# A change to a kernel

A Trainium2 kernel in raw Bass. Each change is traced through the code before it is run; then its result is given, and at the end why.

## The inputs

From the reference program:

~~~python
D_MODEL = 1024
BATCH = 1
SEQ = 2048
DEPTH = 1
DEC_BATCH = 1
DEC_SEQ = 32
PAST_LEN = 1024
CHUNK = 64
D_MIX = 2 * D_MODEL
N_MIX_GROUPS = 4
D_GROUP = D_MIX // N_MIX_GROUPS
CONV_W = 4
LRU_BLOCK = 64
LRU_BLOCKS = D_GROUP // LRU_BLOCK
LRU_C = 8.0
RWKV_HEAD = 64
RWKV_HEADS = D_GROUP // RWKV_HEAD
RWKV_RANK_W = 64
RWKV_RANK_A = 64
RWKV_SHIFT_W = 3 * D_GROUP + RWKV_RANK_W + RWKV_RANK_A
RWKV_DECAY_SCALE = 0.6065306597126334
RWKV_LN_EPS = 64e-5
SSD_HEAD = 64
SSD_HEADS = D_GROUP // SSD_HEAD
SSD_STATE = 64
SSD_GROUPS = 2
SSD_CONV_CH = D_GROUP + 2 * SSD_GROUPS * SSD_STATE
HGRN_HEADS = 8
HGRN_DK = D_GROUP // HGRN_HEADS
HGRN_DV = D_GROUP // HGRN_HEADS
MEM_LEN = 256
MEM_HEADS = 4
MEM_HEAD_DIM = D_MODEL // MEM_HEADS
NORM_EPS = 1e-6
SPLITS = (D_GROUP, D_GROUP, RWKV_SHIFT_W, D_GROUP, SSD_CONV_CH, SSD_HEADS, D_GROUP, D_GROUP, D_GROUP, D_GROUP, D_GROUP)
D_IN_PROJ = 8 * D_GROUP + RWKV_SHIFT_W + SSD_CONV_CH + SSD_HEADS
~~~

The reference program's inputs, by name, type and shape:

~~~text
x_prompt: float32 [1, 2048, 1024]
x_sample: float32 [1, 32, 1024]
state_lru_conv: float32 [1, 1, 3, 512]
state_lru_h: float32 [1, 1, 512]
state_rwkv_shift: float32 [1, 1, 1664]
state_rwkv_wkv: float32 [1, 1, 8, 64, 64]
state_ssd_conv: float32 [1, 1, 3, 768]
state_ssd_h: float32 [1, 1, 8, 64, 64]
state_hgrn_s: float32 [1, 1, 8, 64, 64]
cache_mem_k: float32 [1, 1, 256, 4, 256]
cache_mem_v: float32 [1, 1, 256, 4, 256]
mem_prompt: float32 [1, 256, 1024]
g_pre: float32 [1, 1024]
g_post: float32 [1, 1024]
g_pre_x: float32 [1, 1024]
g_post_x: float32 [1, 1024]
w_in: float32 [1, 1024, 6536]
w_out: float32 [1, 2048, 1024]
lru_conv_w: float32 [1, 4, 512]
lru_conv_b: float32 [1, 512]
lru_w_r: float32 [1, 8, 64, 64]
lru_b_r: float32 [1, 512]
lru_w_i: float32 [1, 8, 64, 64]
lru_b_i: float32 [1, 512]
lru_lambda: float32 [1, 512]
rwkv_mu: float32 [1, 1664]
rwkv_w0: float32 [1, 512]
rwkv_w_up: float32 [1, 64, 512]
rwkv_a0: float32 [1, 512]
rwkv_a_up: float32 [1, 64, 512]
rwkv_k_k: float32 [1, 512]
rwkv_k_a: float32 [1, 512]
rwkv_r_k: float32 [1, 8, 64]
rwkv_ln_g: float32 [1, 512]
rwkv_ln_b: float32 [1, 512]
ssd_conv_w: float32 [1, 4, 768]
ssd_conv_b: float32 [1, 768]
ssd_dt_bias: float32 [1, 8]
ssd_a_log: float32 [1, 8]
ssd_d: float32 [1, 8]
ssd_norm_g: float32 [1, 512]
hgrn_lb_logits: float32 [1, 512]
hgrn_norm_g: float32 [1, 512]
mem_g: float32 [1, 1024]
mem_w_q: float32 [1, 1024, 1024]
mem_w_k: float32 [1, 1024, 1024]
mem_w_v: float32 [1, 1024, 1024]
mem_w_o: float32 [1, 1024, 1024]
~~~

## The kernel

This version passes the check below. Parts that the changes do not touch are left out, as marked.

~~~python
from contextlib import ExitStack
import concourse.bass as bass
from concourse import mybir
F32 = mybir.dt.float32
F32R = mybir.dt.float32r
ALU = mybir.AluOpType
ACT = mybir.ActivationFunctionType
AX_X = mybir.AxisListType.X
P = 128
BANK = 512
D_MODEL = 1024
D_GROUP = 512
CONV_W = 4
HALO = CONV_W - 1
HEADS = 8
# ... lines 16 to 47 left out
    def at(self, name, ago=0):
        return self.sem, self.base + (self.index[name] - ago * len(self.names))
# ... lines 50 to 940 left out
                pe.wait_ge(dt_vec, 3)
                pe.matmul(ps[:, 7, 0:TD * HEADS].rearrange("p (t h) -> p t h", h=HEADS), triu, dt_out[:, :, 1, :],
                          start=True, stop=True).then_inc(dt_summed, 1)
            def rwkv_up(m):
                q, g = m // GROUPS, m % GROUPS
                if m == 0:
                    pe.wait_ge(up_w_in, 32)
                    pe.wait_ge(lru_tanh, 2 * LRU_ITEMS)
                pe.wait_ge(wl_tanh, GROUPS)
                at_least(pe, rw_tanh, 2 * m)
                for k, half in enumerate((slice(0, 64), slice(64, 128))):
                    last = pe.matmul(ps[:, 5 + k, 0:N], up_w[half, q * P:(q + 1) * P], rw_lora[half, g * N:(g + 1) * N], start=True, stop=True)
                last.then_inc(rw_up, 1)
            def rwkv_norm(m):
                if m == 0:
                    pe.wait_ge(headones_made, 1)
                pe.wait_ge(rw_square, m + 1)
                at_least(pe, rw_root, 2 * m)
                pe.matmul(ps[:, 7, 0:N], headones[:, :], rw_kk[:, :], start=True, stop=True).then_inc(rw_norm, 1)
            UNROLLED = R_UNIT + 4 * 4
            pe.wait_ge(lead_made, 2)
            g = 0
            for t in range(NT + 1):
                turn(t)
                tiles = min(NT, ((g + 1) * N - 1) // P) + 1
                if t >= min(NT, tiles + 1):
                    if g == 0:
                        pe.wait_ge(w_split_made, 1)
                    pe.wait_ge(high_made, tiles)
                    pe.wait_ge(h_split, tiles)
                    early_group(g)
                    g += 1
            assert g == GROUPS
            pe.wait_ge(lru_w_in, 16 * len(lru_blocks))
            for u in range(UNROLLED):
                pe.wait_ge(w_split_made, u + 1)
                for g in range(GROUPS):
                    if u:
                        group(u, u % 2, g)
                    for stage, m in lru_stages(u, g):
                        if stage == 0:
                            lru_gates(m)
                    for stage, m in rwkv_stages(u, g):
                        if stage == 0:
                            rwkv_up(m)
                        else:
                            rwkv_norm(m)
                if u == 1:
                    turn_dt()
                if u == 3:
                    sum_dt()
            with pe.Fori(UNROLLED // 2, UNITS // 2) as i:
                for j in range(2):
                    pe.wait_ge(w_split_made, 2 * i + j + 1)
                    for g in range(GROUPS):
                        group(2 * i + j, j, g)
    return used
STEPS = {
    'mixp': {
        'pe': [
            'tu2_0', 'tu2_1', 'keys', 'q4_0', 'q4_1', 'bonus', 'tu4_0', 'tu4_1', 'h_att', 'q8_0', 'q8_1',
            'h_keys', 'tu8_0', 'tu8_1', 'q16_0', 'q16_1', 'tu16_0', 'tu16_1', 'q32_0', 'q32_1', 'tu32_0',
            'tu32_1', 'h_kv', 'rhs0', 'sa0', 'kv0', 'rhs1', 'sa1', 'y_rwkv0', 'kv1', 'h_out', 'y_rwkv', 'yd_ms',
            'yb_mean', 'yb_var',
        ],
        'vector': [
            'qi4_0_0', 'qi4_1_0', 'b_key0', 'bonus_v', 'qi8_0_0', 'qi8_1_0', 'att_own0', 'att_0', 'att',
            'qi16_0_0', 'qi16_1_0', 'qi32_0_0', 'qi32_1_0', 'rhs0_0', 'h_smid0', 'h_decay0', 'h_state0',
            'sa0_0', 'wkv_sum0', 'wkv0', 'h_smid1', 'h_decay1', 'h_states', 'rhs1_0', 'sa1_0', 'wkv_sum1',
            'wkv1', 'yb_centred', 'yb_normed', 'yd_normed', 'yb_bonus',
        ],
        'vector_last': [
            'y_hgrn', 'y_rwkv',
        ],
        'scalar': [
            'tu2_0_0', 'tu2_1_0', 'v_tok0', 'k_key0', 'tu4_0_0', 'tu4_1_0', 'hk_key0', 'hv_tok0', 'tu8_0_0',
            'tu8_1_0', 'tu16_0_0', 'tu16_1_0', 'tu32_0_0', 'tu32_1_0', 'yd_square', 'yd_copy', 'yb_copy',
            'yd_ln', 'yd_rms', 'yb_square', 'yb_ln', 'yb_rstd',
        ],
        'pool': [
# ... lines 1021 to 1027 stand in the diff
            'd_x', 'yc_inter', 'yc_intra', 'yc_sum', 'yc', 'ssd_decay0', 'ssd_decay1', 'ssd_state', 'mt_pt',
            't_off0', 't0', 'qi2_0_0', 'qi2_1_0', 'nt_qt', 'y_ssd',
        ],
        'scalar_front': [
            'seg_exp', 'd_last_exp', 'e_acs0', 'e_acs1', 'tot0', 'tot1', 'b_tok', 'yc_square', 'yc_ln',
            'yc_rms',
        ],
        'pool_front': [
            'yc_gain', 'lev2_0', 'u_off0', 'u00', 'lev4_0', 'lev8_0', 'lev16_0', 'lev32_0',
        ],
    },
    'attp': {
        'pe_mix': [
            'mix',
        ],
        'pe_att': [
            'hx_turned', 'scores', 'p_turned', 'att',
        ],
        'vec_mix': [
            'mix_gain', 'x1', 'hx',
        ],
        'vec_att': [
            'max', 'neg_max', 'inverse', 'probs', 'att_gain', 'out',
        ],
        'act_mix': [
            'mix_root_squares', 'mix_root_ln', 'mix_root', 'x1_root_squares', 'x1_root_ln', 'x1_root',
        ],
        'act_att': [
            'hxT', 'exp0', 'exp1', 'exp2', 'exp3', 'pT', 'att_root_squares', 'att_root_ln', 'att_root',
        ],
    },
}
def make_masks(nc, ctx, L, tag):
    def sb(name, shape):
        return ctx.enter_context(nc.sbuf_tensor(f"{tag}_{name}", shape, F32))
    c = {
        "ident": sb("ident", [P, P]),
        "ones": sb("ones", [P, P]),
        "headones": sb("headones", [P, P]),
        "headmean": sb("headmean", [P, P]),
        "triu": sb("triu", [P, P]),
        "causal": sb("causal", [P, 2, L]),
        "subcausal": sb("subcausal", [P, L]),
        "eye": sb("eye", [P, L]),
    }
    levels = []
    n = 1
    while n < L:
        levels.append(n)
        n *= 2
    for n in levels:
        c[f"up{n}"] = sb(f"up{n}", [P, L])
    c["low1"] = sb("low1", [P, L])
    c["levels"] = levels
    return c
def fill_masks(pool, link, c, L):
    half = [slice(0, 64), slice(64, 128)]
    link(pool.memset(c["ones"][:, :], 1.0 / 512))
    link(pool.memset(c["headones"][:, :], 0.0))
    link(pool.memset(c["headmean"][:, :], 0.0))
    for a in half:
        link(pool.memset(c["headones"][a, a], 1.0))
        link(pool.memset(c["headmean"][a, a], 1.0 / 64))
    link(pool.memset(c["triu"][:, :], 1.0))
    link(pool.affine_select(out=c["triu"][:, :], in_=c["triu"][:, :], compare_op=ALU.is_ge,
                            fill=0.0, base=0, pattern=[[1, P]], channel_multiplier=-1))
    link(pool.memset(c["causal"][:, :, :], 1.0))
    link(pool.memset(c["subcausal"][:, :], 1.0))
    link(pool.memset(c["eye"][:, :], 0.0))
    link(pool.memset(c["low1"][:, :], 0.0))
    for n in c["levels"]:
        link(pool.memset(c[f"up{n}"][:, :], 0.0))
        v = c[f"up{n}"][:, :].rearrange("p (b r) -> p b r", r=2 * n)
        link(pool.memset(v[:, :, n:2 * n], 1.0))
    v = c["low1"][:, :].rearrange("p (b r) -> p b r", r=2)
    link(pool.memset(v[:, :, 0:1], 1.0))
    for a in half:
        for k, base in ((0, -1), (1, 0)):
            v = c["causal"][a, k, :]
            link(pool.affine_select(out=v, in_=v, compare_op=ALU.is_ge, fill=0.0, base=base,
# ... lines 1108 to 1173 left out
def mixer_pass(nc, tag, T, TS, TT, L, pc, h_ends, r_ends, dts, yt, constants, states_out, ahead, ahead_in, top, gate_io0,
# ... lines 1175 to 1177 left out
    rows = [slice(0, P)]
    halves = [slice(0, 64), slice(64, 128)]
    hrows = [slice(0, L), slice(64, 64 + L)]
    with ExitStack() as ctx:
# ... lines 1182 to 1207 left out
        cb = sb("cb", [P, 2, TT])
# ... lines 1209 to 1276 left out
        v_f = Steps(sem("vector_front_steps"), "vector_front", table)
        a_f = Steps(sem("scalar_front_steps"), "scalar_front", table)
        g_f = Steps(sem("pool_front_steps"), "pool_front", table)
        front_steps = (pe_f, v_f, a_f, g_f)
# ... lines 1281 to 1284 left out
        def valid(more):
            return slice(0, TT if more else TS)
        assert NCH == 2 and TT == P and L == HEAD and len(rows) == 1
# ... lines 1288 to 1322 left out
        def _(sync):
# ... lines 1324 to 1363 left out
            def store(i, j):
                v_l.iteration(i)
                sync.wait_ge(*v_l.at("y_rwkv"))
                sync.wait_ge(*v_f.before())
# ... lines 1368 to 1434 left out
        def _(pool):
# ... lines 1436 to 1449 left out
            def level(n):
                for r in rows:
                    mul(g_f, both(lev[n], r), both(mt_pt[:, :, :, 0:L], r), bc(c[f"up{n}"][r, :], 1, NCH * PAIRS), f"lev{n}_{r.start}")
            def head_first():
                pool.wait_ge(*v_f.at("mt_pt"))
                level(2)
                for r in rows:
                    mul(g_f, uinv[r], mt_pt[r, :, :, 0:L], bc(bc(c["up1"][r, :], 1, PAIRS), 1, NCH), f"u_off{r.start}")
                for r in rows:
# ... lines 1459 to 1479 left out
            def body(j, n, more, now, coming):
                pool.wait_ge(*v_s.at("bonus_v"))
                mul(g_s, bv[:, :, :], bv[:, :, :], bc(kvec[:, 1, :], 2, TT), "bonus_bias", ALU.add)
                if more:
                    front_gain()
                pool.wait_ge(*a_s.at("yd_copy"))
                w = valid(more)
                mul(g_s, yd[:, :, w], yd[:, :, w], bc(gains[:, 1, :], 2, w.stop), "yd_gain")
                if more:
# ... lines 1489 to 1491 left out
                if more:
# ... lines 1493 to 1497 left out
        def _(act):
            load_ln_and_exp(nc, act)
            def memory(first, count):
                for n in range(first, first + count):
                    name, k, half = units[n]
                    src = ps[:, UNIT_BANKS[n % 2], :]
                    of = lambda x: x.rearrange("p (k t) -> p k t", t=P)
                    act.wait_ge(filled, n + 1)
                    if name == "memT":
                        for c in range(4 * half, 4 * half + 4):
                            last = act.activation(memT[:, c, k * P:(k + 1) * P], of(src)[:, c % 4, :], ACT.Identity, scale=mem_gain[0][:, c:c + 1])
                    elif name == "kvT":
                        a, m = k
                        last = act.activation(kvT[:, a, 4 * half:4 * half + 4, m * P:(m + 1) * P], of(src), ACT.Copy)
                    elif name == "wqT":
                        last = act.activation(wqT[k % 2][:, 4 * half:4 * half + 4, :], of(src), ACT.Copy)
                    else:
                        o = staged.index((name, k))
                        if o < 2:
                            act.wait_ge(filled, first_of("kv", (0, 0)))
                        else:
                            act.wait_ge(staged_out[o % 2], 16 * (o // 2))
                        dst = stage[:, o % 2, half * BANK:(half + 1) * BANK]
                        if name == "kv":
                            last = act.activation(dst, src, ACT.Identity, scale=mem_rstd[:, k[1]:k[1] + 1])
                        elif name == "qk":
                            last = act.activation(dst, src, ACT.Identity, scale=mem_gain[1][:, k:k + 1])
                        else:
                            last = act.activation(dst, src, ACT.Copy)
                    last.then_inc(emptied, 1)
                    if name in ("kv", "qk", "vo") and half:
                        act.wait_ge(emptied, n + 1)
                        dst = folded[0][k, :, :] if name == "qk" else folded[1][k, :, :] if name == "vo" else \
                            mem_out[k[0]][0, 0].rearrange("(m p) h d -> p m (h d)", p=P)[:, k[1], :]
                        act.dma_start(dst, stage[:, o % 2, :]).then_inc(staged_out[o % 2], 16)
            act.wait_ge(mem_in, 48)
            memory(0, 4)
# ... lines 1535 to 1553 left out
            def front_ssd():
                act.wait_ge(*v_f.at("seg_clamped"))
                f(seg[0:TT, :, :], seg[0:TT, :, :], ACT.Exp, "seg_exp")
                act.wait_ge(*v_f.at("d_last"))
# ... lines 1558 to 1563 left out
            def front_b_tok():
                act.wait_ge(*pe_f.at("x_tok"))
                f(b_tok[0:TT, :], ps[0:TT, 0, 0:P], ACT.Copy, "b_tok")
            def front_square():
                act.wait_ge(*v_f.at("yc"))
                f(yc2[:, :, :], yc[:, :, :], ACT.Square, "yc_square")
            def front_norm_ln():
                act.wait_ge(*pe_f.at("yc_ms"))
# ... lines 1572 to 1575 left out
            def front():
                memory(4, 4)
                act.wait_ge(constants.made, 1)
                front_ssd()
                memory(8, 2)
                front_b_tok()
                memory(10, 5)
                front_square()
                memory(15, 1)
                front_norm_ln()
                front_norm_exp()
                memory(16, len(units) - 16)
            def body(j, n, more, now, coming):
                def level(m):
                    first = 1 if m == c["levels"][-1] else 0
                    for k in range(NCH):
                        act.wait_ge(*pe_s.at(f"tu{m}_{k}"))
                        for r in rows:
# ... lines 1594 to 1597 left out
                for r in rows:
# ... lines 1599 to 1602 left out
                for r in rows:
# ... lines 1604 to 1607 left out
                if more:
# ... lines 1609 to 1611 left out
                if more:
                    front_b_tok()
                    front_square()
                w = valid(more)
# ... lines 1616 to 1618 left out
                if more:
# ... lines 1620 to 1637 left out
        def _(pe):
# ... lines 1639 to 1651 left out
            def memory(first, count):
                for n in range(first, first + count):
                    name, k, half = units[n]
                    bank = UNIT_BANKS[n % 2]
                    four = lambda t: ps[:, bank, (t % 4) * P:(t % 4 + 1) * P]
                    ts = range(4 * half, 4 * half + 4)
                    cols = slice(half * BANK, (half + 1) * BANK)
                    if n >= 2:
                        pe.wait_ge(emptied, n - 1)
                    if name == "memT":
                        pe.wait_ge(mem_in, 48)
                        for t in ts:
                            last = pe.transpose(four(t), stage[:, k, t * P:(t + 1) * P], ident[:, :])
                    elif name == "kv":
                        a, m = k
                        pe.wait_ge(emptied, first_of("kv", (0, 0)))
                        for t in range(KT):
                            pe.wait_ge(slot_in[t], 16 * (a + 1))
                            last = mm(ps[:, bank, :], memT[:, t, m * P:(m + 1) * P], ring[:, t, cols], t == 0, t == KT - 1)
                            if m == MT - 1 and half and t < KT - 1:
                                last.then_inc(slots_read, 1)
                    elif name == "kvT":
                        a, m = k
                        pe.wait_ge(emptied, unit_at["kv", k, half] + 1)
                        for t in ts:
                            last = pe.transpose(four(t), stage[:, staged.index(("kv", k)) % 2, t * P:(t + 1) * P], ident[:, :])
                    elif name == "wqT":
                        pe.wait_ge(slot_in[k], 16 * 3)
                        for t in ts:
                            last = pe.transpose(four(t), ring[:, k, t * P:(t + 1) * P], ident[:, :])
                    elif name == "qk":
                        pe.wait_ge(emptied, max(unit_at["wqT", k, half], unit_at["kvT", (0, MT - 1), half]) + 1)
                        for h in range(2 * half, 2 * half + 2):
                            for d in range(2):
                                last = mm(ps[:, bank, (h % 2) * MEM_LEN:(h % 2 + 1) * MEM_LEN],
                                          wqT[k % 2][:, 2 * h + d, :], kvT[:, 0, 2 * h + d, :], d == 0, d == 1)
                    else:
                        pe.wait_ge(emptied, unit_at["kvT", (1, MT - 1), 1] + 1)
                        for d in range(2):
                            t = 2 * (k // MT) + d
                            pe.wait_ge(slot_in[t], 16 * 4)
                            last = mm(ps[:, bank, :], kvT[:, 1, t, (k % MT) * P:(k % MT + 1) * P], ring[:, t, cols], d == 0, d == 1)
                    last.then_inc(filled, 1)
            def front_sums(j, prev):
                if prev:
                    pe.wait_ge(*v_s.at("att"))
                    pe.wait_ge(*a_s.at(f"hk_key{rows[-1].start}"))
                for h in range(HEADS):
                    row = dt_in[j][0:TT, 1, h:h + 1].broadcast_to([TT, P])
                    last = mm(tile_of(3 + h // 4)[:, h % 4, :], row, c["triu"][0:TT, 0:TT])
                last.then_inc(*pe_f.did("sums"))
            def front_cb(j):
                pe.wait_ge(*v_f.at("seg"))
                mm(ps[0:TT, 0, 0:TT], xbc[j][halves[0], 4, :], xbc[j][halves[0], 5, :]).then_inc(*pe_f.did("cb0"))
                pe.wait_ge(*pe_f.last())
                mm(ps[0:TT, 0, TT:2 * TT], xbc[j][halves[1], 4, :], xbc[j][halves[1], 5, :]).then_inc(*pe_f.did("cb"))
            def front_x_tok(j, prev):
                if prev:
                    pe.wait_ge(*a_s.at(f"hv_tok{rows[-1].start}"))
                pe.wait_ge(*v_f.at("cb"))
                for t in range(4):
                    pe.transpose(ps[0:TT, 5, t * P:(t + 1) * P], xbc[j][:, t, :], ident[:, :])
                pe.transpose(ps[0:TT, 0, 0:P], xbc[j][:, 4, :], ident[:, :]).then_inc(*pe_f.did("x_tok"))
            def front_ssd(j, state):
                ssd_h = state[1]
                pe.wait_ge(*v_f.at("x_dd"))
                pe.wait_ge(*a_f.at("b_tok"))
                for h in range(HEADS):
                    mm(tile_of(3)[halves[h % 2], h // 2, :], x_dt[0:TT, h, :], seg[0:TT, h, :])
                for h in range(4):
                    last = mm(tile_of(4)[halves[h % 2], h // 2, :], ssd_h[halves[0], h, :], xbc[j][halves[0], 5, :])
                last.then_inc(*pe_f.did("ssd_inter0"))
                pe.wait_ge(*pe_f.last())
                for h in range(4, HEADS):
                    mm(tile_of(4)[halves[h % 2], h // 2, :], ssd_h[halves[1], h - 4, :], xbc[j][halves[1], 5, :])
                for g in range(2):
                    last = mm(ps[halves[g], 5, 0:4 * HEAD], b_tok[0:TT, halves[g]],
                              x_dd[0:TT, 4 * g:4 * g + 4, :].rearrange("p h v -> p (h v)"))
                last.then_inc(*pe_f.did("ssd"))
            def front_norm():
                pe.wait_ge(*a_f.at("yc_square"))
                for t in range(4):
                    last = mm(ps[:, 0, 0:TT], c["ones"][:, :], yc2[:, t, :], t == 0, t == 3)
                last.then_inc(*pe_f.did("yc_ms"))
            def front():
                pe.wait_ge(constants.ident_made, 1)
                memory(0, 8)
                pe.wait_ge(constants.made, 1)
                pe.wait_ge(constants.loaded, 16 * len(constants.loads))
                turn_states(lambda k: constants.turn[:, k, :, :], 3)
                pe.wait_ge(states_set, 1)
                in_ready(pe, 0, 0)
                front_sums(0, False)
                memory(8, 1)
                front_cb(0)
                memory(9, 1)
                front_x_tok(0, False)
                memory(10, 3)
                front_ssd(0, prompt)
                memory(13, 3)
                front_norm()
# ... lines 1753 to 1761 stand in the diff
                for k in range(NCH):
                    for h in range(HEADS):
                        hh, q = h % 2, h // 2
                        last = mm(ps[hrows[hh], o, (k * PAIRS + q) * width:(k * PAIRS + q + 1) * width],
                                  left(hh, q, k), right(hh, q, k))
                return last
            def chan(x):
                return lambda hh, q, k: chunk(x[halves[hh], q, :], k)
            def turn(bank, x):
                for q in range(PAIRS):
                    last = pe.transpose(ps[:, bank, q * TT:(q + 1) * TT], x[:, q, :], ident[:, :])
                return last
            def toks(x):
                return lambda hh, q, k: x[hrows[hh], k, q, :]
            def scores(bank, left, j):
                for k in range(NCH):
                    for h in range(HEADS):
                        hh, q = h % 2, h // 2
                        last = mm(ps[hrows[hh], bank + k, q * 2 * L:(q + 1) * 2 * L].rearrange("p (a t) -> p a t", a=2),
                                  chunk(left[halves[hh], q, :], k), chunk(kr[j][halves[hh], q, :, :], k))
                return last
            def of_chunk(bank, at, left, right, k):
                for h in range(HEADS):
                    hh, q = h % 2, h // 2
                    last = mm(ps[hrows[hh], bank + k, at + q * L:at + (q + 1) * L],
                              left[hrows[hh], k, q, :], right[hrows[hh], k, q, :])
                return last
            def head_scores(j):
                pe.wait_ge(*v_f.at("ssd_state"))
                scores(5, bneg[j], j).then_inc(*pe_f.did("mt"))
                by_head(4, lambda hh, q, k: chunk(kr[j][halves[hh], q, 0, :], k), chan(bneg[j]), L).then_inc(*pe_f.did("n_off"))
            def head_level():
                pe.wait_ge(*g_f.at(f"lev2_{rows[-1].start}"))
                pe.wait_ge(*v_f.at("t0"))
                for k in range(NCH):
                    of_chunk(6, 0, lev[2], tinv, k).then_inc(*pe_f.did(f"q2_{k}"))
            def head_nt(j):
                pe.wait_ge(*a_f.at("yc_ln"))
                scores(3, khat[j], j).then_inc(*pe_f.did("nt"))
            def body(j, n, more, state, coming):
                jn, nn = next_of(j, n)
                wkv = state[0]
                def q_level(m):
                    for k in range(NCH):
                        pe.wait_ge(*a_s.at(f"tu{m // 2}_{k}_{rows[-1].start}"))
                        pe.wait_ge(*g_f.at(f"lev{m}_{rows[-1].start}", 1))
                        of_chunk(6, 0, lev[m], tinv, k).then_inc(*pe_s.did(f"q{m}_{k}"))
                def tu_level(m):
                    for k in range(NCH):
                        if m == 2:
                            pe.wait_ge(*v_f.at(f"qi2_{k}_{rows[-1].start}", 1))
                            if k:
                                pe.wait_ge(*a_s.before())
                        else:
                            pe.wait_ge(*v_s.at(f"qi{m}_{k}_{rows[-1].start}"))
                        if m != c["levels"][-1]:
                            of_chunk(1, 0, uinv, qi, k)
                        of_chunk(1, 4 * L, qi, uinv, k).then_inc(*pe_s.did(f"tu{m}_{k}"))
                pe.wait_ge(*g_f.at(f"u0{rows[-1].start}", 1))
                tu_level(2)
                pe.wait_ge(*v_f.at("nt_qt", 1))
                turn(3, rv[j])
                turn(4, bneg[j])
                turn(5, khat[j]).then_inc(*pe_s.did("keys"))
                q_level(4)
                mm(ps[:, 0, 0:4 * TT], c["headones"][:, :], flat(rk[j])).then_inc(*pe_s.did("bonus"))
                tu_level(4)
                pe.wait_ge(*v_s.at("bonus_v"))
                pe.wait_ge(*a_s.at(f"k_key{rows[-1].start}"))
                ready(pe, j, n)
                last = by_head(0, chan(hk[j]), chan(hq[j]), L)
                if NSUB == 2:
                    for k in range(NCH):
                        for h in range(HEADS):
                            hh, q = h % 2, h // 2
                            o = ps[64 * hh:64 * hh + SUB, 3, (k * PAIRS + q) * SUB:(k * PAIRS + q + 1) * SUB]
                            last = mm(o, hk[j][halves[hh], q, k * L:k * L + SUB], hq2[j][halves[hh], q, k * L + SUB:(k + 1) * L])
                last.then_inc(*pe_s.did("h_att"))
                q_level(8)
                pe.wait_ge(*v_s.at(f"b_key{rows[-1].start}"))
                turn(4, hk2[j])
                turn(5, hv[j]).then_inc(*pe_s.did("h_keys"))
                tu_level(8)
                if more:
                    in_ready(pe, jn, nn)
                    front_sums(jn, True)
                else:
                    pe.wait_ge(*v_s.at("att"))
                    pe.wait_ge(*a_s.at(f"hk_key{rows[-1].start}"))
                    turn_states(lambda k: (prompt[0][NCH % 2], prompt[1])[k][:, :, :], 3)
                q_level(16)
                tu_level(16)
                if more:
                    front_cb(jn)
                pe.wait_ge(*a_s.at(f"hv_tok{rows[-1].start}"))
                def states():
                    for k in range(NCH):
                        for h in range(HEADS):
                            hh, q = h % 2, h // 2
                            last = mm(ps[halves[hh], 6, (k * PAIRS + q) * HEAD:(k * PAIRS + q + 1) * HEAD],
                                      hk_key[hrows[hh], k, q, :], hv_tok[hrows[hh], k, q, :])
                    return last
                if L > 32:
                    q_level(32)
                if more:
                    front_x_tok(jn, True)
                if L > 32:
                    tu_level(32)
                pe.wait_ge(*v_s.at(f"qi{c['levels'][-1]}_{NCH - 1}_{rows[-1].start}"))
                states().then_inc(*pe_s.did("h_kv"))
                pe.wait_ge(*a_s.at(f"tu{c['levels'][-1]}_{NCH - 1}_{rows[-1].start}"))
                def outputs_hgrn():
                    pe.wait_ge(*v_s.at("h_states"))
                    for k in range(NCH):
                        for h in range(HEADS):
                            hh, q = h % 2, h // 2
                            o = chunk(ps[halves[hh], 7, q * TT:(q + 1) * TT], k)
                            mm(o, hs_mid[halves[hh], k, q, :], chunk(hq2[j][halves[hh], q, :], k), True, False)
                            last = mm(o, hv_tok[hrows[hh], k, q, :], att[hrows[hh], k, q, :], False, True)
                    last.then_inc(*pe_s.did("h_out"))
                def outputs_rwkv(k, heads):
                    now = wkv[k % 2]
                    o = lambda hh, q: chunk(ps[halves[hh], 2, q * TT:(q + 1) * TT], k)
                    for q in range(heads.start // 2, heads.stop // 2):
                        for hh in range(2):
                            mm(o(hh, q), now[halves[hh], q, :], chunk(kr[j][halves[hh], q, 1, :], k), True, False)
                        for hh in range(2):
                            mm(o(hh, q), sa[k][hrows[hh], q, :], mt_pt[hrows[hh], k, q, L:2 * L], False, False)
                        for hh in range(2):
                            last = mm(o(hh, q), v_tok[hrows[hh], k, q, :], nt_qt[hrows[hh], k, q, L:2 * L], False, True)
                    return last
                for k in range(NCH):
                    now = wkv[k % 2]
                    if k:
                        pe.wait_ge(*v_s.at(f"wkv{k - 1}"))
                    for h in range(HEADS):
                        hh, q = h % 2, h // 2
                        o = ps[hrows[hh], 1, q * HEAD:(q + 1) * HEAD]
                        mm(o, chunk(kr[j][halves[hh], q, 0, :], k), now[halves[hh], q, :], True, False)
                        last = mm(o, nt_qt[hrows[hh], k, q, 0:L], v_tok[hrows[hh], k, q, :], False, True)
                    last.then_inc(*pe_s.did(f"rhs{k}"))
                    if more and k == 0:
                        front_ssd(jn, coming)
                    if k:
                        outputs_rwkv(k - 1, range(4, 6))
                    pe.wait_ge(*v_s.at(f"rhs{k}_{rows[-1].start}"))
                    for h in range(HEADS):
                        hh, q = h % 2, h // 2
                        last = mm(ps[hrows[hh], 1, 256 + q * HEAD:256 + (q + 1) * HEAD], uinv[hrows[hh], k, q, :], rhs[hrows[hh], q, :])
                    last.then_inc(*pe_s.did(f"sa{k}"))
                    if k:
                        outputs_rwkv(k - 1, range(6, HEADS)).then_inc(*pe_s.did(f"y_rwkv{k - 1}"))
                    pe.wait_ge(*v_s.at(f"sa{k}_{rows[-1].start}"))
                    for h in range(HEADS):
                        hh, q = h % 2, h // 2
                        o = ps[halves[hh], 1, q * HEAD:(q + 1) * HEAD]
                        mm(o, b_key[hrows[hh], k, q, :], sa[k][hrows[hh], q, :], True, False)
                        last = mm(o, k_key[hrows[hh], k, q, :], v_tok[hrows[hh], k, q, :], False, True)
                    last.then_inc(*pe_s.did(f"kv{k}"))
                    if k < NCH - 1:
                        outputs_rwkv(k, range(0, 4))
                outputs_hgrn()
                if more:
                    front_norm()
                outputs_rwkv(NCH - 1, range(HEADS)).then_inc(*pe_s.did("y_rwkv"))
                if more:
                    head_scores(jn)
                else:
                    pe.wait_ge(*v_s.at(f"wkv{NCH - 1}"))
                    turn_states(lambda k: (wkv[NCH % 2], state[1])[k][:, :, :], 5)
                pe.wait_ge(*a_s.at("yd_copy"))
                w = valid(more)
                mm(tile_of(7)[:, :, w], c["headmean"][:, :], yd2[:, :, w]).then_inc(*pe_s.did("yd_ms"))
# ... lines 1935 to 1946 stand in the diff
        @block.vector
        def _(vec):
            count = [0]
            def link(ins):
                count[0] += 1
                ins.then_inc(vec_link, 1)
                vec.wait_ge(vec_link, count[0])
            vec.wait_ge(mem_in, 48)
            vec.tensor_scalar(mem_gain[1], mem_gain[1], float(MEM_HEAD_DIM) ** -0.5, None, ALU.mult).then_inc(mem_scaled, 1)
            vec.wait_ge(constants.made, 1)
            vec.wait_ge(constants.loaded, 16 * len(constants.loads))
            for s in (prompt[0][0][:, :, :], prompt[1][:, :, :], prompt[2][:, :, :]):
                link(vec.memset(s, 0.0))
            vec.wait_ge(turn_pe, 1)
            for k, s in enumerate((sample[0][0], sample[1])):
                link(vec.tensor_copy(s[:, :, :].rearrange("p q v -> p (q v)"), ps[:, 3 + k, 0:4 * HEAD]))
            vec.sem_inc(states_set, 1)
            MUL, ADD, SUBTRACT = ALU.mult, ALU.add, ALU.subtract
            def rows_of(x, bank, name):
                for k in range(NCH):
                    for hh in range(2):
                        last = vec.tensor_copy(x[hrows[hh], k, :, :], turned(bank, k, hh))
                last.then_inc(*v_s.did(name))
            def makers(steps):
                def tt(o, a, b, op, name):
                    vec.tensor_tensor(o, a, b, op).then_inc(*steps.did(name))
                def ts(o, a, s1, s2, op0, op1, name):
                    vec.tensor_scalar(o, a, s1, s2, op0, *([op1] if op1 is not None else [])).then_inc(*steps.did(name))
                def stt(o, a, s1, b, op0, op1, name):
                    vec.scalar_tensor_tensor(o, a, s1, b, op0, op1).then_inc(*steps.did(name))
                def copy(o, a, name):
                    vec.tensor_copy(o, a).then_inc(*steps.did(name))
                def scan(o, a, b, name):
                    flat = [x.rearrange("p a t -> p (a t)") if len(x.shape) == 3 else x for x in (o, a, b)]
                    vec.tensor_tensor_scan(*flat, 0.0, MUL, ADD).then_inc(*steps.did(name))
                def own():
                    vec.wait_ge(*steps.last())
                return tt, ts, stt, copy, scan, own
            def four(b):
                return ps[:, b, 0:4 * TT].rearrange("p (q t) -> p q t", q=4)
            def eight(b):
                return ps[:, b:b + 2, 0:4 * TT].rearrange("p b (q t) -> p b q t", q=4)
            def as8(x):
                return x[:, :, :].rearrange("p (b q) t -> p b q t", b=2)
            def by_block(x):
                return x[:, :, :].rearrange("p a (c u t) -> p (a c) u t", c=NCH, u=NSUB)
            tt, ts, stt, copy, scan, own = makers(v_f)
            def front_seg(j):
                vec.wait_ge(*pe_f.at("sums"))
                acs = dt_in[j][0:TT, 2, :]
                seg4 = seg[0:TT, :, :].rearrange("p (b q) t -> p b q t", b=2)
                tt(seg4, eight(3)[0:TT], bc(acs, 2, TT).rearrange("p (b q) t -> p b q t", b=2), SUBTRACT, "seg")
                own()
                ts(seg[0:TT, :, :], seg[0:TT, :, :], 0.0, None, ALU.min, None, "seg_clamped")
                tt(d_last[0:TT, 0, :].rearrange("p (b q) -> p b q", b=2), eight(3)[0:TT, :, :, TT - 1],
                   acs.rearrange("p (b q) -> p b q", b=2), SUBTRACT, "d_last")
            def front_scores(j):
                vec.wait_ge(*pe_f.at("cb"))
                cb_ps = ps[0:TT, 0, 0:2 * TT].rearrange("p (g t) -> p g t", g=2)
                tt(cb[0:TT, :, :], cb_ps, bc(c["triu"][0:TT, 0:TT], 1, 2), MUL, "cb")
                vec.wait_ge(*a_f.at("d_last_exp"))
                tt(d_last[0:TT, 1, :], d_last[0:TT, 0, :], dt_in[j][0:TT, 0, :], MUL, "d_last_dt")
                own()
                for g in range(2):
                    sg = seg[0:TT, 4 * g:4 * g + 4, :]
                    tt(sg, sg, bc(cb[0:TT, g, :], 1, 4), MUL, f"ssd_scores{g}")
            def front_x(j):
                vec.wait_ge(*pe_f.at("x_tok"))
                x_tok = ps[0:TT, 5, 0:D_GROUP].rearrange("p (h v) -> p h v", h=HEADS)
                tt(x_dt[0:TT, :, :], x_tok, bc(dt_in[j][0:TT, 0, :], 2, HEAD), MUL, "x_dt")
                tt(x_dd[0:TT, :, :], x_tok, bc(d_last[0:TT, 1, :], 2, HEAD), MUL, "x_dd")
                tt(yc[:, :, :], xbc[j][:, 0:4, :], bc(kvec[:, 2, :], 2, TT), MUL, "d_x")
            def front_inter():
                vec.wait_ge(*pe_f.at("ssd"))
                tt(yc2[:, :, :], four(4), e_acs[:, :, :], MUL, "yc_inter")
            def front_yc(j, n, w):
                own()
                tt(yc[:, :, :], yc[:, :, :], four(3), ADD, "yc_intra")
                own()
                tt(yc[:, :, :], yc[:, :, :], yc2[:, :, :], ADD, "yc_sum")
# ... lines 2027 to 2042 left out
            def masked(bank, dst, name):
                for r in rows:
                    tt(dst[r].rearrange("p c q t -> p c (q t)").rearrange("p c (q t) -> p c q t", q=PAIRS),
                       ps[r, bank:bank + NCH, 0:8 * L].rearrange("p c (q t) -> p c q t", q=PAIRS),
                       bc(bc(c["causal"][r, :, :].rearrange("p a t -> p (a t)"), 1, PAIRS), 1, NCH), MUL,
                       name if r is rows[-1] else f"{name}_0")
            def qi_of(op, m, k, r, name):
                op(qi[r, k, :, :], ps[r, 6 + k, 0:4 * L].rearrange("p (m t) -> p m t", t=L), bc(c["eye"][r, :], 1, PAIRS), ADD, name)
            def head_inverse():
                vec.wait_ge(*pe_f.at("mt"))
                masked(5, mt_pt, "mt_pt")
                vec.wait_ge(*pe_f.at("n_off"))
                for r in rows:
                    tt(tinv[r], ps[r, 4, 0:NCH * 4 * L].rearrange("p (c q t) -> p c q t", c=NCH, t=L),
                       bc(bc(c["low1"][r, :], 1, PAIRS), 1, NCH), MUL, f"t_off{r.start}")
                own()
                for r in rows:
                    tt(tinv[r], tinv[r], bc(bc(c["eye"][r, :], 1, PAIRS), 1, NCH), ADD, "t0" if r is rows[-1] else "t0_0")
            def head_level():
                for k in range(NCH):
                    vec.wait_ge(*pe_f.at(f"q2_{k}"))
                    for r in rows:
                        qi_of(tt, 2, k, r, f"qi2_{k}_{r.start}")
            def head_nt():
                vec.wait_ge(*pe_f.at("nt"))
                masked(3, nt_qt, "nt_qt")
            def front():
# ... lines 2070 to 2078 left out
                head_nt()
# ... lines 2080 to 2088 left out
            def body(j, n, more, state, coming, i, earlier):
                jn, nn = next_of(j, n)
# ... lines 2091 to 2095 left out
                def qi_level(m):
                    for k in range(NCH):
                        vec.wait_ge(*pe_s.at(f"q{m}_{k}"))
                        for r in rows:
# ... lines 2100 to 2102 left out
                for r in rows:
# ... lines 2104 to 2112 left out
                for r in rows:
                    btt(mats(att, r), bank_mats(0, r), bc(c["subcausal"][r, :], 1, NCH * PAIRS), MUL,
                        "att" if NSUB == 1 and r is rows[-1] else f"att_own{r.start}")
# ... lines 2116 to 2121 left out
                if more:
                    in_ready(vec, jn, nn)
                    front_seg(jn)
                    front_scores(jn)
                if L > 32:
                    qi_level(32)
                if more:
                    front_x(jn)
# ... lines 2130 to 2140 left out
                for k in range(NCH):
                    for stage, at, dst in (("rhs", 0, rhs), ("sa", 256, sa[k])):
                        vec.wait_ge(*pe_s.at(f"{stage}{k}"))
                        for r in rows:
# ... lines 2145 to 2147 left out
                        if more and k == NCH - 1:
                            if stage == "rhs":
                                front_inter()
                            else:
                                front_yc(jn, nn, valid(coming is prompt))
# ... lines 2153 to 2159 left out
                if more:
# ... lines 2161 to 2164 left out
                w = valid(more)
                vec.wait_ge(*pe_s.at("yb_mean"))
                btt(yb[:, :, w], yb[:, :, w], four(2)[:, :, w], SUBTRACT, "yb_centred")
                if more:
                    head_level()
                    head_nt()
# ... lines 2171 to 2176 left out
                if more:
                    front_norm(jn, valid(coming is prompt))
            v_s.start(vec)
            v_f.start(vec)
# ... lines 2181 to 2403 left out
def cross_pass(nc, T, TS, hx_src, x1_src, y, g_post_x, qk, vo, g_pre_x, w_q, w_o, cache_k, cache_v):
# ... lines 2405 to 2413 left out
    with ExitStack() as ctx:
# ... lines 2415 to 2477 left out
        def rows(b):
# ... lines 2479 to 2556 left out
        def _(act):
# ... lines 2558 to 2563 left out
            def sample(name):
# ... lines 2565 to 2576 left out
                elif name == "out":
                    c = small_s[:, 0:1]
                    act.activation(junk[0:TS, :], rows(6), ACT.Square, accum_out=c).then_inc(root_s, 1)
# ... lines 2580 to 2610 left out
        def _(vec):
# ... lines 2612 to 2627 left out
            def sample(name):
# ... lines 2629 to 2644 left out
                elif name == "out":
                    vec.wait_ge(rooted_s, 1)
                    vec.tensor_tensor(hx_s, rows(6), gain[0:TS, :], ALU.mult).then_inc(made_s, 1)
# ... lines 2648 to 2847 left out
~~~

## The check

Each version is built for the chip and then run in the instruction-level simulator with its race detector on. The run must end, and the outputs must be finite and agree with the reference within bounds. A version can fail by a data race, a semaphore race, a deadlock, NaN or inf, wrong values, a read of memory that it has not written, or a refusal by the build. The simulator fills memory that was never written with NaN and refuses most reads of bytes that still belong to an earlier tile. The race detector takes semaphore waits and drains, with what follows from them, as order. Queue order serves between TensorE's matmuls and transposes, except in the row-tile case below; on another engine it does not order a compute instruction's write after an earlier compute instruction's read, whatever the distance. It also counts as data races, when nothing orders them, two engines on one PSUM bank and 32-partition quadrant, reads included; two matmuls from different row tiles of one tiling mode into one bank and quadrant; and two Pool instructions in which different Q7 cores both read or both write the same 16 partitions, the cores being counted from each operand's start partition. A wait on an engine's compute instruction covers its earlier compute instructions. Most reads of SBUF or PSUM bytes last written under another tensor's name are refused, padding included.

## Change 1, to the kernel above

~~~diff
--- before.py
+++ after.py
@@ -1021,7 +1021,7 @@
             'bonus_bias', 'yd_gain', 'yb_gain',
         ],
         'pe_front': [
-            'sums', 'cb0', 'cb', 'x_tok', 'ssd_inter0', 'ssd', 'yc_ms', 'mt', 'n_off', 'q2_0', 'q2_1', 'nt',
+            'sums', 'cb0', 'cb', 'x_tok', 'ssd_inter0', 'ssd', 'yc_ms', 'mt', 'n_off', 'nt', 'q2_0', 'q2_1',
         ],
         'vector_front': [
             'seg', 'seg_clamped', 'd_last', 'cb', 'd_last_dt', 'ssd_scores0', 'ssd_scores1', 'x_dt', 'x_dd',
@@ -1753,9 +1753,9 @@
                 memory(16, 1)
                 head_scores(0)
                 memory(17, 1)
+                head_nt(0)
+                memory(18, 2)
                 head_level()
-                memory(18, 2)
-                head_nt(0)
                 memory(20, len(units) - 20)
                 pe.wait_ge(emptied, len(units))
             def by_head(o, left, right, width):
@@ -1935,12 +1935,11 @@
                 pe.wait_ge(*a_s.at("yb_copy"))
                 mm(tile_of(2)[:, :, w], c["headmean"][:, :], yb[:, :, w]).then_inc(*pe_s.did("yb_mean"))
                 if more:
+                    head_nt(jn)
                     pe.wait_ge(*a_s.at("yd_ln"))
                     head_level()
                 pe.wait_ge(*a_s.at("yb_square"))
                 mm(tile_of(2)[:, :, w], c["headmean"][:, :], yb2[:, :, w]).then_inc(*pe_s.did("yb_var"))
-                if more:
-                    head_nt(jn)
             pe_s.start(pe)
             pe_f.start(pe)
             straight(front, body)
~~~

### Trace

1. The diff, hunk by hunk.
   - `pe_front` table: `'nt'` moves ahead of `'q2_0', 'q2_1'`, which shifts the counts of those three names on `pe_f`.
   - PE `front()`: `head_nt(0)` now runs after `memory(17, 1)` and before `memory(18, 2)` and `head_level()`. It touches banks 3 and 4 and the steps `nt`, `q2_*`.
   - PE `body`: `head_nt(jn)` moves from after `yb_var` to right after `yb_mean`, ahead of `pe.wait_ge(*a_s.at("yd_ln"))` and `head_level()`.

2. Table against issue order. `front()` issues `mt`, `n_off`, `nt`, `q2_0`, `q2_1`. `body` issues `head_scores(jn)` (`mt`, `n_off`), then `nt`, then `head_level` (`q2_0`, `q2_1`). Both match the new list `'mt', 'n_off', 'nt', 'q2_0', 'q2_1'`. Eleven names stay before the last one, so the length is unchanged at 12. The increments agree with their names.

3. Waits on the shifted counts. The vector engine still does `head_level()` and then `head_nt()` in `body`. Its `wait_ge(*pe_f.at("q2_0"))` now also requires `nt`, and its later wait for `nt` is already met. That is harmless for meaning. The vector table and the vector order are untouched.

4. Banks of `head_nt`. `scores(3, khat[j], j)` writes `ps[hrows[hh], bank + k, q * 2 * L:(q + 1) * 2 * L]`. With L = 64 and NCH = 2, k = 0 fills bank 3 and k = 1 fills bank 4. For q = 0..3 the columns are 0:128, 128:256, 256:384 and 384:512, so the whole of bank 4 is overwritten on both partition halves.

5. What is in bank 4 at that moment? `head_scores` ends with `by_head(4, ..., chan(bneg[j]), L).then_inc(*pe_f.did("n_off"))`. Its width is 64, so k = 0, q = 0 takes columns 0:64 and k = 1, q = 3 takes 448:512. Bank 4 is full of `n_off`. Its reader is the vector engine: `vec.wait_ge(*pe_f.at("n_off"))`, then `tt(tinv[r], ps[r, 4, 0:NCH * 4 * L]..., f"t_off{r.start}")`.

6. Does anything hold `nt` until `t_off0` has read? In the old order `head_level` came first, with `pe.wait_ge(*v_f.at("t0"))`. The table places `t0` after `t_off0`, so that wait covered the bank 4 read. In the new order the only wait inside `head_nt` is `pe.wait_ge(*a_f.at("yc_ln"))`. The scalar engine reaches `yc_ln` through `act.wait_ge(*pe_f.at("yc_ms"))`, and `yc_ms` precedes `mt`. Part of that function is left out, but the printed wait concerns the norm only.

7. Other waits between `n_off` and `nt` at start-up. `memory(17, 1)` executes `pe.wait_ge(emptied, 16)`, met by scalar unit 15, which is issued before `front_norm_ln`. None of this involves the vector engine's `t_off0`. The `ssd_state` wait in `head_scores` precedes the `n_off` write and, by the table, precedes `mt_pt` and `t_off0`. So the PE can enter bank 4 while the vector engine is still in `masked(5, mt_pt, ...)` or in the `t_off0` read itself.

8. The same question in `body`. Between `n_off` and `nt` stand `yd_copy` with `yd_ms`, and `yb_copy` with `yb_mean`. The printed PE waits are on scalar steps. `yb_copy` follows the `y_rwkv` output, and no printed line ties it to `t_off0`. The hazard repeats there.

9. Bank 3. Its last reader is `yc_intra` (`four(3)`), and the `ssd_state` wait covers it through the vector order. Bank 3 closes. Bank 4's earlier reader `yc_inter` closes the same way. Only the `n_off` read stays open.

10. Banks 6 and 7 for `head_level`. It still waits for `t0` (after `mt_pt`, which read 5 and 6) and, in `body`, for `yd_ln` before bank 7 is reused. These waits kept their place, so this part closes.

11. Could the earlier `yc_ln` wait in `body` form a cycle? It would need `yc_ln` to be queued behind `yb_ln`, which needs `yb_var`, now after `nt`. The scalar order in `body` is left out, so this stays undecided. Start-up has no such chain, because `front_norm_ln` follows `front_square` and `memory(15, 1)`. Start-up is met first.

12. Weight of the finding. The Trainium skill's PSUM page says a TensorE write and a VectorE read on one bank and quadrant must be guarded by a semaphore. It says the hardware does not arbitrate: it raises a collision error and readers mostly get wrong data. Here the write of `nt` into bank 4 and the `t_off0` read are unordered on every schedule, already in `front()`. Wrong `tinv` values are possible, but only if the overwrite wins. The hidden scalar order could at most add a later hang. Forecast: a data race on PSUM bank 4 between `nt` and `t_off0`.

Verdict before the run: it fails with a data race (chance of passing: 4 in 100).

### Result

The version failed with a data race.

~~~text
PsumBankConflict: PSUM bank conflict (core 0): PE WRITE(mixp_ps) and the earlier DVE READ(mixp_ps) both use PSUM bank 4, partitions 0-31, and nothing orders them: the earlier instruction is DVE instruction #1190 and engine PE is only synchronized with DVE instructions through #1188.
Prior Instruction I-21654 : DVE TensorTensor wait:S[mixp_pe_front_steps]>=10 out=[dt.float32@mixp_tu_inv_set:[[1024, 128], [512, 2], [1, 256]]] in=[dt.float32@mixp_ps_set+2048:[[4096, 128], [1, 512]], dt.float32@mixc_low1_set:[[64, 128], [0, 2], [0, 4], [1, 64]]] op=AluOpType.mult  update:S[mixp_vector_front_steps]++1
Current Instruction I-11121 :  PE Matmult out=[dt.float32@mixp_ps_set+2048:[[4096, 64], [1, 128]]] in=[dt.float32@mixp_kr0_set+64:[[1024, 64], [128, 2], [1, 64]], dt.float32@mixp_rw_in0_set+576:[[2048, 64], [1, 64]]] start_tensor_calc=True stop_tensor_calc=True tile_size=(64, 64) tile_position=(0, 0) 
~~~

## Trying a fix

Steps 5 and 6 found it. The prior `TensorTensor`, DVE #1190, is `t_off0` reading bank 4 through `mixc_low1`; the current `Matmult` is `nt`, and PE knows DVE only through #1188. One wait for `t_off0` inside `head_nt` guards both `front()` and `body`.

~~~diff
--- before.py
+++ after.py
@@ -1797,4 +1797,5 @@
                     of_chunk(6, 0, lev[2], tinv, k).then_inc(*pe_f.did(f"q2_{k}"))
             def head_nt(j):
+                pe.wait_ge(*v_f.at(f"t_off{rows[-1].start}"))
                 pe.wait_ge(*a_f.at("yc_ln"))
                 scores(3, khat[j], j).then_inc(*pe_f.did("nt"))
~~~

The wait puts every `nt` matmul after the bank 4 read, and `t_off0` itself needs only `n_off`, issued earlier. No count changes. The remaining risk is in `body`: if the left-out scalar order queues `yc_ln` behind `yb_ln`, `nt` ahead of `yb_var` deadlocks. Since `yc_ms` is issued before `y_rwkv`, `yc_ln` likely comes earlier, so a pass is favoured. Chance of passing: 77 in 100.

The patched version passed the check.

The pass confirms that `t_off0` was the missing order and that `body` meets no deadlock in the simulator; the patched version was not run on a chip. The patch cures the fault and keeps the change. It gives up overlap of the bank 3 chunk with that read; the wait could stand before the k = 1 matmuls. The wait of `t_off0` is on `n_off` alone, but it also stands behind `mt_pt` and the rest of the vector queue, whose place in `body` is in left-out lines. The forecast's scalar order was a guess about left-out lines too.

## Why change 1 failed

Before the change, `head_level()` preceded `head_nt`, and its `pe.wait_ge(*v_f.at("t0"))` protected the bank 4 read. The deciding rule, in the check's text and on the Trainium skill's PSUM page, is that two engines on one bank and quadrant need a semaphore. The page says the chip does not arbitrate, raises a collision error and mostly gives readers wrong data, so a chip run is exposed too (not run).

The trace in hindsight. Steps 5 and 6 decided it, and they hold. Step 12's "but only if the overwrite wins" is too narrow: by the PSUM page, which that step cites, the collision itself can give the reader wrong data.

Step 8's "The hazard repeats there" rests on left-out scalar lines; no run reported it. Step 9's closing of banks 3 and 4 against older readers is consistent with the pass. Step 11 left a possible cycle in `body` open; the patched version keeps the same order and passes, so the simulator met no deadlock there.

To carry over. When a matmul group is moved ahead of another on TensorE, list the waits it inherited from the group it passes, and check every PSUM bank it writes, including `bank + k`, for another engine's read or write that only such a wait covered.
